# A change to a kernel

A Trainium2 kernel in Tile. Each change is traced through the code before it is run; then its result is given, and at the end why.

## The inputs

From the reference program:

~~~python
D_MODEL = 1024
BATCH = 1
SEQ = 1024
DEPTH = 2
DEC_BATCH = 1
DEC_SEQ = 64
PAST_LEN = 256
CHUNK = 64
Q_BLOCK = 128
N_MEM = 256
MEM_HEADS = 4
MEM_HD = 64
MEM_W = MEM_HEADS * MEM_HD
MIX_W = D_MODEL - MEM_W
RET_HEADS = 6
RET_HD = MIX_W // RET_HEADS
RET_THETA = 10000.0
DIFF_HEADS = 6
DIFF_HD = MIX_W // (2 * DIFF_HEADS)
ROPE_THETA = 500000.0
ROT_DIM = DIFF_HD // 4
D_FF = -(-8 * D_MODEL // (3 * 256)) * 256
ALPHA = (2 * DEPTH) ** 0.25
BETA = (8 * DEPTH) ** -0.25
N_RET = (DEPTH + 1) // 2
N_DIFF = DEPTH // 2
LN_EPS = 1e-5
NEG_INF = -1e30
kernel_name = "chunk_causal_retention_diffattn_memory_encoder_step"
~~~

The reference program's inputs, by name, type and shape:

~~~text
x_prompt: float32 [1, 1024, 1024]
x_sample: float32 [1, 64, 1024]
mem_prompt: float32 [1, 256, 1024]
cache_ret_state: float32 [1, 1, 6, 128, 128]
cache_diff_k: float32 [1, 1, 256, 6, 128]
cache_diff_v: float32 [1, 1, 256, 6, 128]
cache_mem_k: float32 [2, 1, 256, 4, 64]
cache_mem_v: float32 [2, 1, 256, 4, 64]
ret_w_in: float32 [1, 1024, 3328]
ret_gn_g: float32 [1, 768]
diff_w_in: float32 [1, 1024, 2560]
diff_lambda_q1: float32 [1, 64]
diff_lambda_k1: float32 [1, 64]
diff_lambda_q2: float32 [1, 64]
diff_lambda_k2: float32 [1, 64]
diff_subln_g: float32 [1, 128]
w_mem_kv: float32 [2, 1024, 512]
w_o: float32 [2, 1024, 1024]
ln1_g: float32 [2, 1024]
ln1_b: float32 [2, 1024]
w_gate: float32 [2, 1024, 2816]
w_up: float32 [2, 1024, 2816]
w_down: float32 [2, 2816, 1024]
ln2_g: float32 [2, 1024]
ln2_b: float32 [2, 1024]
~~~

## The kernel

This version passes the check below. Parts that the changes do not touch are left out, as marked.

~~~python
import math
from collections import deque
import numpy as np
import concourse.bacc as _bacc
import concourse.bass as bass
import concourse.tile as tile
from concourse import mybir
from concourse.bass_utils import run_bass_kernel_spmd
from concourse.masks import make_identity
F32 = mybir.dt.float32
F32R = mybir.dt.float32r
AF = mybir.ActivationFunctionType
OP = mybir.AluOpType
AX = mybir.AxisListType
D = 1024
# ... lines 16 to 18 left out
KT = D // 128
NM = 256
MH = 4
# ... lines 22 to 24 left out
MIX = HEADS * HD
PAST = 256
CHUNK = 64
DFF = 2816
NFF = DFF // 128
DEPTH = 2
ALPHA = (2 * DEPTH) ** 0.25
EPS = 1e-5
LAM_INIT = 0.8 - 0.6 * math.exp(-0.3)
NEG = -1e30
SETS = ((0, 2, 1, 3, 8), (4, 6, 5, 7))
GROUPS = ((0, 288), (576, 256))
COLS = (32, 160, 320, 448, 576, 704, 832, 960, 0)
# ... lines 38 to 47 stand in the diff
RING_WORDS = 8192
RING_GATE_UP = 7168
SPARE = 6
EXTRA = 6
SPACING = 700
FIRST = 6
LOWLAG = 3000
LNLAG = 2
XTLAG = 1
def steps(text):
    out = []
    for w in text.split():
        op, _, n = w.partition(":")
        out.append((int(n), op))
    return out
STEP = {
    "m": steps("f:3 S:2 T:1 f:2 X:3 S1:2 V:3 f:1 O:4 V2:3 f:8 E:0 S2:2"),
    0: steps("f:3 T:1 S:2 f:1 S1:2 f:2 X:3 V:3 O:4 f:1 f:1 f:1 f:8 E:0 V2:3 S2:2"),
    1: steps("S:2 f:3 X:3 T:1 f:1 f:2 V:3 S1:2 f:1 f:8 E:0 O:4 V2:3 S2:2"),
}
STEP["w"] = STEP[1]
STEP["s"] = steps("S:2 f:3 X:3 f:1 f:2 V:3 S1:2 f:1 T:1 f:8 E:0 O:4 V2:3 S2:2")
RAWS = 2
NT4 = 12
NS2 = 10
def constants():
    f = np.float32
    pos = np.concatenate([np.arange(SEQ), PAST + np.arange(SAMP), np.zeros(64)]).astype(f)
    def angles(theta, rot):
        half = rot // 2
        inv = np.exp(f(-math.log(theta)) * np.arange(half, dtype=f) * f(2.0) / f(rot)).astype(f)
# ... lines 79 to 101 left out
class Weights:
    def __init__(self, kern):
        self.k = kern
        self.raws = []
        self.by_tag = {}
        self.units = []
        self.place = []
        self.slot = {}
        self.done_at = {}
        self.raw = {}
        self.raw_at = {}
        self.next_raw = 0
        self.next_split = 0
# ... lines 115 to 123 left out
        self.low_on_pool = set()
        self.before_split = {}
        self.released = set()
        self.dest = {}
        self.late = {}
        self.wait_xt = set()
    def add_raw(self, loads, tag="raw"):
        j = len(self.raws)
        if j < FIRST:
            tag = "raw" if j < RAWS else "first"
        same = self.by_tag.setdefault(tag, [])
        depth = SPARE if tag == "spare" else RAWS
        before = same[-depth] if tag != "first" and len(same) >= depth else None
# ... lines 137 to 142 stand in the diff
        self.raws.append([load, "own", None, -1, 0])
        self.late[j] = len(self.units)
        return j
    def add_unit(self, cols, raws, src, x=None, after_split=None, after_low=None):
        u = len(self.units)
        self.units.append((cols, raws, src, after_split, after_low))
        for j in raws:
            self.raws[j][3] = u
        if x is None:
            w = 2 * cols
            if self.ptr < RING_GATE_UP < self.ptr + w:
                self.ptr = RING_GATE_UP
# ... lines 155 to 158 left out
            self.place.append(("ring", self.ptr, sorted(before - {-1})))
            self.ptr += w
        else:
            before = {self.x_owner[x]}
            self.x_owner[x] = u
            self.place.append(("extra", x, sorted(before - {-1})))
        return u
    def add(self, loads, cols=512, extra=None, tag="raw"):
        j = self.add_raw(loads, tag)
        return [self.add_unit(cols, [j], lambda e=e: self.raw[j][:, e, :cols], extra[e] if extra else None)
                for e in range(2)][0]
    def emit_raw(self):
        j = self.next_raw
        k = self.k
        loads, tag, _, _, spot = self.raws[j]
        if tag == "own":
            raw = None
            loads()
            loads = []
        elif tag == "spare":
            raw = k.spare(spot)
        elif tag == "raw":
            raw = k.rawp.tile([128, 2, 512], F32, name=f"raw{j}", tag="raw", bufs=RAWS)
        else:
            raw = k.t4([128, 2, 512], name="raw")
        for view, src in loads:
            k.nc.sync.dma_start(view(raw), src)
        self.raw[j] = raw
        self.raw_at[j] = k.pe
        self.next_raw += 1
    def raw_ok(self):
        j = self.next_raw
        if j < FIRST:
# ... lines 192 to 201 stand in the diff
        kind, at, before = self.place[u]
        if kind == "extra" and not self.x_ready:
            return False
        if u in self.wait_xt and not self.k.xt_free:
            return False
        return all(v in self.done_at and self.k.pe - self.done_at[v] >= lag for v in before)
    def storage(self, u):
        kind, at, _ = self.place[u]
        cols = self.units[u][0]
        k = self.k
        if kind == "ring" and at >= RING_GATE_UP:
            return k.ring_end[:, at - RING_GATE_UP:at - RING_GATE_UP + 2 * cols].rearrange("p (a n) -> p a n", a=2)
        if kind == "ring":
            return k.ring[:, at:at + 2 * cols].rearrange("p (a n) -> p a n", a=2)
        if at < 4:
            if at // 2 not in self.x_tiles:
                self.x_tiles[at // 2] = k.h9([128, 2, 2, 512], F32R, "wx")
            return self.x_tiles[at // 2][:, at % 2]
        if at not in self.x_tiles:
            self.x_tiles[at] = k.t4([128, 2, 512], F32R, "wx")
        return self.x_tiles[at]
    def need(self, raws, u):
# ... lines 224 to 229 stand in the diff
            if self.next_raw <= max(raws):
                self.emit_raw()
    def prepare(self, u):
        f = self.before_split.pop(u, None)
        if f:
            self.need(self.units[u][1], u)
            f()
    def emit_split(self):
        u = self.next_split
        k = self.k
        cols, raws, src, after_split, _ = self.units[u]
        self.need(raws, u)
# ... lines 242 to 245 left out
        self.slot[u] = s
        self.next_split += 1
        self.high_at.append(k.pe)
# ... lines 249 to 251 left out
        if u + 1 in self.before_split and (k.xt_free or u + 1 not in self.wait_xt):
            self.prepare(u + 1)
    def emit_low(self):
        u = self.next_low
        s = self.slot[u]
        cols, raws, src, _, after_low = self.units[u]
        e = self.k.nc.gpsimd if cols == 384 or u in self.low_on_pool else self.k.nc.vector
        v = src()
        e.tensor_tensor(s[:, 1], v, s[:, 0].bitcast(F32), op=OP.subtract)
# ... lines 261 to 265 left out
    def pump(self):
# ... lines 267 to 269 left out
        if self.next_low < self.next_split and k.pe - self.high_at[self.next_low] >= LOWLAG:
            self.emit_low()
        u = self.next_split
        if u >= len(self.place) or k.pe - self.last < SPACING:
# ... lines 274 to 276 left out
        j = max(self.units[u][1])
        if j not in self.raw or k.pe - self.raw_at[j] < 3500:
            return
        self.emit_split()
    def get(self, u):
        while self.next_split <= u:
            assert self.free(self.next_split, 0), (u, self.next_split)
            self.emit_split()
        while self.next_low <= u:
            self.emit_low()
        return self.slot[u]
# ... lines 288 to 290 left out
class Kern:
    def __init__(self, tc, ins, outs):
# ... lines 293 to 298 left out
        self.xt_free = False
        self.W = Weights(self)
        self.pending = deque()
    def mm(self, out, l, r, start, stop, n, fp32=False, chain=False):
        self.nc.tensor.matmul(out, l, r, start=start, stop=stop, skip_group_check=chain)
# ... lines 304 to 308 left out
    def s2(self, shape, dt=F32, name="s2"):
        self.cnt = getattr(self, "cnt", 0) + 1
        return self.s2p.tile(shape, dt, name=f"{name}_{self.cnt}", tag="s2", bufs=NS2)
    def t4(self, shape, dt=F32, name="t4"):
        self.cnt = getattr(self, "cnt", 0) + 1
        return self.t4p.tile(shape, dt, name=f"{name}_{self.cnt}", tag="t4", bufs=NT4)
# ... lines 315 to 317 left out
    def sm(self, shape, tag, bufs, dt=F32):
        self.cnt = getattr(self, "cnt", 0) + 1
        return self.smp.tile(shape, dt, name=f"{tag}_{self.cnt}", tag=tag, bufs=bufs)
    def ps(self, shape, tag="A"):
        self.cnt = getattr(self, "cnt", 0) + 1
        return self.psp.tile(shape, F32, name=f"ps{tag}_{self.cnt}", tag=tag, bufs=2)
    def split_h(self, h, src):
        self.nc.scalar.activation(h, src, AF.Copy)
    def split_l(self, l, src, h):
        self.nc.vector.tensor_tensor(l, src, h.bitcast(F32), op=OP.subtract)
# ... lines 328 to 333 left out
    def rows(self, k, part, c, n):
        return self.xt[k // 4][:, k % 4, part, c:c + n]
    def plan_weights(self):
        W = self.W
# ... lines 338 to 340 left out
        def u2(u, a, b):
            return lambda raw: raw[:, u, a:b]
        self.u_kv, self.u_mq, self.u_head, self.u_wo = {}, {}, {}, {}
        self.u_p, self.u_d = {}, {}
        def kv(l):
            src = i["w_mem_kv"][l]
            for k in range(0, KT, 2):
                b = W.add([(lambda raw: raw, src[k * 128:(k + 2) * 128, :].rearrange("(u p) n -> p u n", p=128))])
                for e in range(2):
                    self.u_kv[l, k + e] = (b + e, 0)
        def layer(l):
# ... lines 352 to 354 left out
            for k in range(0, KT, 4):
                b = W.add([(lambda raw: raw.rearrange("p u (e n) -> p (u e) n", e=2),
# ... lines 357 to 359 left out
            for h in range(HEADS):
                for k in range(0, KT, 2):
# ... lines 362 to 364 left out
                    for e in range(2):
                        src = win[(k + e) * 128:(k + e + 1) * 128, :blocks * MIX]
                        src = src.rearrange("p (b n) -> p b n", b=blocks)[:, :, h * 128:(h + 1) * 128]
                        loads.append((lambda raw, e=e: raw[:, e, :blocks * 128].rearrange("p (b n) -> p b n", b=blocks), src))
                    b = W.add(loads, blocks * 128, extra)
# ... lines 370 to 373 left out
            for g in range(len(SETS)):
                for half in range(2):
                    for k in range(0, KT, 2):
                        b = W.add([(lambda raw: raw,
                                    wo[k * 128:(k + 2) * 128, half * 512:(half + 1) * 512].rearrange("(u p) n -> p u n", p=128))])
                        for e in range(2):
                            self.u_wo[l, g, half, k + e] = (b + e, 0)
# ... lines 381 to 389 left out
    def plan_gate_up(self, l):
        W = self.W
        raws, sums = {}, {}
        def raw(name, ff, tag):
            src = self.i[name][l][:, ff * 128:(ff + 1) * 128].rearrange("(k p) n -> p k n", p=128)
            return W.add_raw([(lambda raw: raw.rearrange("p u (k n) -> p (u k) n", k=4), src)], tag)
        def part(ff, which, half):
            return W.raw[raws[ff][which]][:, half, :]
        def combine(ff):
            tt = self.nc.gpsimd.tensor_tensor
            s1, s2 = (self.s2([128, 512], name="sum") for _ in range(2))
            sums[ff] = s1, s2
            tt(s1, part(ff, 1, 0), part(ff, 1, 1), op=OP.add)
            tt(s2, s1, part(ff, 0, 0), op=OP.subtract)
            tt(part(ff, 1, 0), part(ff, 0, 0), part(ff, 1, 0), op=OP.subtract)
        def combine4(ff):
            self.nc.gpsimd.tensor_tensor(sums[ff][1], part(ff, 0, 1), sums[ff][1], op=OP.subtract)
        def first(ff):
            raws[ff] = raw("w_gate", ff, "raw"), raw("w_up", ff, "t4")
            g, u = raws[ff]
            self.u_p[l, ff, 1] = W.add_unit(512, [g, u], lambda: part(ff, 0, 0), after_split=lambda: combine(ff))
        def last(ff):
            g, u = raws[ff]
            self.u_p[l, ff, 3] = W.add_unit(512, [g], lambda: sums[ff][1])
            self.u_p[l, ff, 4] = W.add_unit(512, [u], lambda: part(ff, 1, 1))
        for ff in range(NFF + 1):
            if ff == 1:
                last(0)
            if ff < NFF:
                first(ff)
            if ff > 1:
                last(ff - 1)
            if ff < NFF:
                g, u = raws[ff]
                self.u_p[l, ff, 2] = W.add_unit(512, [g], lambda ff=ff: part(ff, 0, 1))
                self.u_p[l, ff, 6] = W.add_unit(512, [u], lambda ff=ff: sums[ff][1], after_low=lambda ff=ff: combine4(ff))
                self.u_p[l, ff, 7] = W.add_unit(512, [u], lambda ff=ff: part(ff, 1, 0))
# ... lines 427 to 433 stand in the diff
        return self.room[j // 3][:, at:at + 2, :]
    def plan_down(self, l):
        W = self.W
        w = self.i["w_down"][l]
        tt = self.nc.gpsimd.tensor_tensor
        def block(f, odd, half):
# ... lines 440 to 452 stand in the diff
                W.before_split[u] = before
            if p in (3, 2):
                W.low_on_pool.add(u)
# ... lines 456 to 508 stand in the diff
        n = self.ncol(t)
        if halves:
            pts = [self.ps([128, 4, 128], tag) for tag in ("pj", "A")]
        else:
            pt = self.ps([128, KT, 128], "S")
            pts = [pt[:, 0:4], pt[:, 4:8]]
        for k in range(KT):
            self.tr(pts[k // 4][:, k % 4, :n], src[:n, k * 128:(k + 1) * 128], self.ident[:n, :n])
        return pts if halves else pt
    def to_xt(self, t, src, halves=False):
        n = self.ncol(t)
        pt = self.transposed(t, src, halves)
        if t == 8:
            self.XS = self.t4([128, KT, 128], F32R, "XS")
        for e in range(2) if halves else (None,):
            self.put_xt(t, pt[:, :, :n] if e is None else pt[e][:, :, :n], e)
    def put_xt(self, t, pt, half=None):
        n = self.ncol(t)
        if t == 8:
            ks = slice(0, KT) if half is None else slice(4 * half, 4 * half + 4)
# ... lines 529 to 535 left out
        for e in range(2) if half is None else (half,):
            src = pt if half is not None else pt[:, 4 * e:4 * e + 4]
# ... lines 538 to 540 left out
    def own_tiles(self, g):
        if g == 0:
            big = {p: self.h9([128, 2, 4, 288], F32R, f"T{p}") for p in (6, 7)}
            low = [self.t4([128, 3, 288], F32R, "T4") for _ in range(2)]
            last = self.t4([128, 2, 288], F32R, "T4k")
            return big, low, last
        return {p: [self.t4([128, 4, 256], F32R, f"T{p}") for _ in range(2)] for p in (6, 7, 4)}
    def own(self, p, g, part, k, cs):
        t = self.T[g]
        if g == 1:
            return t[p][part][:, k, cs]
        big, low, last = t
        if p != 4:
            return big[p][:, part, k, cs]
        return last[:, part, cs] if k == 3 else low[part][:, k, cs]
    def moving(self, p, g, part, k):
        c, n = GROUPS[g]
        if p in (6, 7, 4):
            return self.own(p, g, part, k, slice(0, n))
        rows, second = {1: (k, 0), 2: (4 + k, 0), 3: (4 + k, 1), 5: (k, 1)}[p]
        return self.rows(rows, part, c + second * n, n)
    def pair(self, ta, tb, X):
# ... lines 563 to 572 left out
        cs = slice(at, at + n)
        y12, y22, t1, t2, t4 = (self.s2([128, 512], name="opd")[:, :4 * n].rearrange("p (k n) -> p k n", k=4)
# ... lines 575 to 577 left out
        nc.vector.tensor_tensor(t1, y12, pa[:, 0:4], op=OP.subtract)
        nc.vector.tensor_tensor(t2, y22, t1, op=OP.subtract)
# ... lines 580 to 583 left out
        nc.vector.tensor_tensor(t4, pa[:, 4:8], t2, op=OP.subtract)
        nc.vector.tensor_tensor(y12, y22, y12, op=OP.subtract)
# ... lines 586 to 591 left out
        for src, p in ((t2, 6), (y12, 7), (t4, 4)):
            for ks in (slice(0, 4),) if p != 4 or g else (slice(0, 3), 3):
                h, l = (self.own(p, g, e, ks, cs) for e in range(2))
                self.split_h(h, src[:, ks])
                self.split_l(l, src[:, ks], h)
    def proj(self, t, n, unit, out, mark):
        c = col(t)
        def piece(k):
            u, off = unit(k)
            s = self.W.get(u)
# ... lines 602 to 611 left out
            if mark and (k == KT - 1 or unit(k + 1)[0] != u):
                self.W.done(u)
        return [lambda k=k: piece(k) for k in range(KT)]
    def merge_sample(self, pj, n):
        tmp = self.s2([64, n], name="mrg")
        self.nc.scalar.activation(tmp, pj[0:64, :n], AF.Copy)
        self.nc.vector.tensor_tensor(tmp, pj[64:128, :n], tmp, op=OP.add)
# ... lines 619 to 623 left out
    def ln_stats(self, t, X):
        nc = self.nc
        n = self.ncol(t)
# ... lines 627 to 631 left out
        nc.vector.tensor_scalar(mv[:n, 2:3], mv[:n, 1:2], EPS, None, op0=OP.add)
        return mv, self.rstd(mv[:n, 2:3], n)
    def ln_apply(self, t, X, g, b, stats, parts=1):
        nc = self.nc
        n = self.ncol(t)
        mv, r = stats
        w = D // parts
        for e in range(parts):
            cs = slice(e * w, (e + 1) * w)
            nc.vector.scalar_tensor_tensor(X[:n, cs], X[:n, cs], mv[:n, 0:1], g[:n, cs], op0=OP.subtract, op1=OP.mult)
            nc.vector.scalar_tensor_tensor(X[:n, cs], X[:n, cs], r[:n], b[:n, cs], op0=OP.mult, op1=OP.add)
    def ln_next(self, q, t, X, g, b, after, parts=1, last=None, lag=1):
        q.append((t, self.ln_stats(t, X[t])))
        while len(q) > (0 if t == last else lag):
            u, st = q.popleft()
            self.ln_apply(u, X[u], g, b, st, parts)
            after(u)
    def load_row(self, src):
        t = self.t4([128, D], name="gb")
        self.nc.sync.dma_start(t, bcast_rows(src, D))
        return t
    def stack_keys(self, ks, pt):
        self.split_h(ks, pt)
        self.nc.vector.tensor_tensor(ks[64:128], pt[64:128], ks[64:128].bitcast(F32), op=OP.subtract)
# ... lines 656 to 659 left out
    def mem_keys(self, ks, kt, dup):
        pt = self.ps([128, MH, 128])
# ... lines 662 to 664 left out
    def mem_cache(self, l):
        nc = self.nc
        ks = self.t4([128, MH, NM], F32R, "KSs")
# ... lines 668 to 670 left out
        for kt in range(2):
# ... lines 672 to 675 left out
            dups.append(d)
# ... lines 677 to 680 left out
    def mem_item(self, l, t, keys, HT):
        nc = self.nc
        n = self.ncol(t)
        s = {}
        def start():
            s["pj"] = self.ps([128, 512], "pj")
            return self.proj(t, 256, lambda k: self.u_mq[l, k], s["pj"][:, :256], t == 8)
        def E():
            src = s["pj"][:, :256] if t < 8 else self.merge_sample(s["pj"], 256)
            s["dup"] = self.s2([128, 512], name="qdup")
            self.dup(s["dup"], src, n, MH)
        def T():
            pt = self.ps([128, MH, 128])
# ... lines 694 to 699 left out
        def S():
            ks = keys[t == 8][0]
            sp = self.ps([128, MH, NM], "S")
            for hd in range(MH):
                self.mm(sp[:n, hd], s["qh"][:, hd, :n], ks[:, hd], True, False, NM)
                self.mm(sp[:n, hd], s["ql"][:, hd, :n], ks[:, hd], False, True, NM)
            s["sp"] = sp
        def S1():
            sp = s["sp"]
            mx = self.sm([128, MH, 3], "mx", 3)
            nc.vector.reduce_max(mx[:n, :, 0], sp[:n], axis=AX.X)
            nc.vector.tensor_scalar(mx[:n, :, 0], mx[:n, :, 0], -0.125, None, op0=OP.mult)
            e = s["e"] = self.h9([128, MH, NM], name="me")
            for hd in range(MH):
                nc.scalar.activation(e[:n, hd], sp[:n, hd], AF.Exp, bias=mx[:n, hd, 0:1], scale=0.125,
# ... lines 715 to 721 left out
        def X():
            pt = self.ps([128, 2, MH, 128], "S")
# ... lines 724 to 729 left out
        def V():
            v = keys[t == 8][1]
            op = self.ps([128, MH, 128])
# ... lines 733 to 739 left out
        return {"start": start, "E": E, "T": T, "S": S, "S1": S1, "S2": S2, "X": X, "V": V}
# ... lines 741 to 746 left out
    def ret_item(self, h, t, hs, HT):
        nc = self.nc
        n = self.ncol(t)
        s = {}
        def start():
# ... lines 752 to 758 left out
            s["pj"] = self.ps([128, 512], "pj")
            return self.proj(t, 512, lambda k: self.u_head[0, h, k], s["pj"], t == 8)
        def E():
# ... lines 762 to 766 left out
            tt = self.s2([128, 512], name="rtt")
# ... lines 768 to 771 left out
            t4 = tt[:n, 256:512].rearrange("p (a b c) -> p a b c", a=2, b=2)
# ... lines 773 to 790 left out
        def S():
            w = s["w"]
            sp = self.ps([128, 128])
            self.mm(sp[:n, :n], w[:, 128:128 + n], w[:, 0:n], True, True, n, fp32=True)
            nc.vector.tensor_tensor(w[:n, 384:384 + n], sp[:n, :n], hs["dm"][:n, :n], op=OP.mult)
        def V():
# ... lines 797 to 848 left out
    def diff_item(self, h, t, hs, HT):
# ... lines 850 to 858 left out
            s["pj"] = self.ps([128, 512], "pj")
# ... lines 860 to 895 left out
        def S():
# ... lines 897 to 902 left out
            for j, (ks, m) in enumerate(chunks):
                sp = self.ps([128, 2, 512], "S")
# ... lines 905 to 946 left out
                pt = self.ps([128, 4, 128], "pj" if q0 else "A")
# ... lines 948 to 956 left out
        def V():
# ... lines 958 to 979 left out
    def mixer(self, l, keys, hooks):
# ... lines 981 to 989 left out
        X = {}
# ... lines 991 to 994 left out
        def get(i, st):
            if 0 <= i < M:
                f = items[i][2].get(st)
                if f:
                    f()
                if st == "O" and items[i][0] == HEADS - 1:
                    self.split_ht(items[i][1], HT)
        for i in range(M):
# ... lines 1003 to 1008 left out
            if kind == "m":
                if t < 8:
                    HT[t] = self.t4([128, KT, 128], name=f"HT{t}")
                else:
                    HT[t] = self.ht8p.tile([128, KT, 64], F32, name=f"HT8_{l}", tag="ht8", bufs=1)
            q = deque(it["start"]())
            def fill(m):
                for _ in range(m):
                    if q:
                        q.popleft()()
            fill(1 if t == 0 else 0)
            late = l == 1 and i > 9 and items[i - 1][1] == 8 and items[i - 1][0] != "w"
            for lag, op in STEP["m" if kind == "m" else "s" if late else "w" if kind == "w" else l]:
                if op == "f":
                    fill(lag)
                else:
                    get(i - lag, op)
                    if op == "O":
                        while self.pending:
                            self.pending.popleft()()
            fill(8)
        return X
    def split_ht(self, t, HT):
        if t == 8:
            self.XS = self.t4([128, KT, 128], F32R, "XS")
        self.put_xt(t, HT[t])
    def x_src(self, l, t):
        n = self.ncol(t)
        if l:
            return self.spill[l, t]
        return self.i["x_prompt"][0, t * 128:(t + 1) * 128, :] if t < 8 else self.i["x_sample"][0]
    def wo_item(self, l, g, t, half, X):
        nc = self.nc
        n = self.ncol(t)
        cs = slice(half * 512, (half + 1) * 512)
        s = {}
        def start():
            if half == 0:
                X[t] = self.t4([128, D], name=f"X{t}")
                nc.sync.dma_start(X[t][:n], self.x_src(l, t))
            s["pj"] = self.ps([128, 512], "pj")
            return self.proj(t, 512, lambda k: self.u_wo[l, g, half, k], s["pj"], t == SETS[g][-1])
        def E():
            pj = s["pj"]
            nc.vector.scalar_tensor_tensor(X[t][:n, cs], X[t][:n, cs], ALPHA, pj[:n], op0=OP.mult, op1=OP.add)
            if t == 8:
                nc.vector.tensor_tensor(X[t][:n, cs], pj[64:128], X[t][:n, cs], op=OP.add)
        return {"start": start, "E": E}
    def wo(self, l, X):
        nc = self.nc
        q = deque()
        g, b = self.load_row(self.i["ln1_g"][l]), self.load_row(self.i["ln1_b"][l])
        self.T = {}
        todo = deque()
        passes = [(0, 1), (1, 0), (1, 1)]
        def after(u):
            nc.gpsimd.dma_start(self.mid[l, u], X[u][:self.ncol(u)])
            if u == 8 or u in (2, 3, 6, 7):
                todo.append((step, lambda: self.pair(8 if u == 8 else u - 2, u, X)))
        step = 0
        for st, half in passes:
            for t in SETS[st]:
                it = self.wo_item(l, st, t, half, X)
# ... lines 1072 to 1074 left out
                if half:
                    self.ln_next(q, t, X, g, b, after, last=SETS[1][-1])
                elif q:
                    u, stt = q.popleft()
                    self.ln_apply(u, X[u], g, b, stt)
                    after(u)
                if todo and todo[0][0] < step:
                    todo.popleft()[1]()
                step += 1
        self.t4_raws = True
        self.pending.extend(f for _, f in todo)
    def gate_up(self, l):
        nc = self.nc
        W = self.W
        tags = ["pj", "A"]
# ... lines 1090 to 1093 left out
        def bank():
            st["i"] += 1
            return self.ps([128, 512], tags[st["i"] % 2])
        def product(ff, p, g, start, last):
            n = w[g]
            u = self.u_p[l, ff, p]
            sl = W.get(u)
            out = s[ff, {1: "c1", 6: "c1", 5: "c1", 3: "c1", 2: "c2", 7: "c3", 4: "c3"}[p], g][:, :n]
            for k in range(4):
                wh, wl = sl[:, 0, k * 128:(k + 1) * 128], sl[:, 1, k * 128:(k + 1) * 128]
                xh, xl = self.moving(p, g, 0, k), self.moving(p, g, 1, k)
                self.mm(out, wh, xh, start and k == 0, False, n, chain=True)
                self.mm(out, wh, xl, False, False, n, chain=True)
                self.mm(out, wl, xh, False, k == 3, n, chain=True)
            if last:
                W.done(u)
# ... lines 1110 to 1113 left out
        def P1(ff, g, last=True):
            s[ff, "c1", g] = bank()
            product(ff, 1, g, True, last)
            nc.scalar.activation(tile(ff, "s1", g), s[ff, "c1", g][:, :w[g]], AF.Copy)
        def P2(ff, g, last=True):
            s[ff, "c2", g] = bank()
            product(ff, 2, g, True, last)
            a = tile(ff, "s1", g)
            nc.vector.tensor_tensor(a, s[ff, "c2", g][:, :w[g]], a, op=OP.add)
            nc.scalar.activation(a, a, AF.Silu)
        def P6(ff, g, last=True):
            product(ff, 6, g, False, last)
            nc.scalar.activation(tile(ff, "s2", g), s[ff, "c1", g][:, :w[g]], AF.Copy)
        def P7(ff, g, last=True):
            if ff == 0:
                s[ff, "c3", g] = bank()
            else:
                if (ff, "S") not in s:
                    s[ff, "S"] = self.ps([128, 2, 512], "S")
                s[ff, "c3", g] = s[ff, "S"][:, g]
            product(ff, 7, g, True, last)
        def P5(ff, g, last=True):
            product(ff, 5, g, False, last)
            a = tile(ff, "s4", g)
            nc.scalar.activation(a, s[ff, "c1", g][:, :w[g]], AF.Copy)
            nc.vector.tensor_tensor(a, s[ff, "c3", g][:, :w[g]], a, op=OP.add)
        def P3(ff, g, last=True):
            product(ff, 3, g, False, last)
# ... lines 1142 to 1144 left out
        def P4(ff, g, last=True):
            product(ff, 4, g, False, last)
            a, b = tile(ff, "s1", g), tile(ff, "s2", g)
            nc.vector.tensor_tensor(b, s[ff, "c3", g][:, :w[g]], b, op=OP.add)
# ... lines 1149 to 1151 left out
        later = deque()
        def store(dst, src):
            later.append([6, dst, src])
        def flush(all=False):
            for x in later:
                x[0] -= 1
            while later and (all or later[0][0] <= 0):
                _, dst, src = later.popleft()
                (nc.gpsimd if dst.dtype == F32R else nc.sync).dma_start(dst, src)
        def stage(i):
            return self.ring_end[:, 512 * i:512 * (i + 1)]
        def operands(ff):
            f, odd = ff // 2, ff % 2
            a, b = s[ff, "s1"], s[ff, "s4"]
            hs = self.sm([128, 128], "hn", 3, F32R)
            for e, x in enumerate((a, b)):
# ... lines 1168 to 1170 left out
            store(self.hs[l, odd, f // 4][:, f % 4, :], hs)
            tt = nc.gpsimd.tensor_tensor
            if not odd:
                store(self.ho[l, 1, f], a)
                tt(stage(0), a, b, op=OP.subtract)
# ... lines 1176 to 1178 left out
            tt(stage(1), b0, b, op=OP.add)
            tt(b0, stage(1), a0, op=OP.subtract)
            tt(a0, a, b0, op=OP.subtract)
            for p, x in ((6, b0), (5, stage(1)), (4, b), (3, a0), (2, a)):
                store(self.ho[l, p, f], x)
        def drain(m=0):
            while len(self.pending) > m:
                self.pending.popleft()()
# ... lines 1187 to 1195 left out
        for ff in range(1, NFF + 1):
# ... lines 1197 to 1201 left out
            for P, f in both:
                if f == 0 and ff == 1:
                    P(0, 1)
                elif f < NFF:
                    for g in range(2):
                        P(f, g, g == 1)
                        flush()
        flush(True)
    def down_start(self, l):
# ... lines 1211 to 1214 left out
        self.load_sample(l, 0, 0)
    def load_h(self, l, i):
        p, f = ORDER[i // NF], i % NF
        raw = self.hraw[i] = self.s2([128, 512], name="hr")
        self.nc.sync.dma_start(raw, self.ho[l, p, f])
    def load_sample(self, l, odd, part):
        x = self.hsam[odd, part] = self.s2([128, 4, 128], F32R, "hs")
        n = min(4, NF - 4 * part)
        self.nc.gpsimd.dma_start(x[:, :n], self.hs[l, odd, part][:, :n])
    def split_op(self, i):
        raw = self.hraw.pop(i)
        if i < 2:
            x = self.t4([128, 2, 512], F32R, "hT")
# ... lines 1228 to 1233 left out
        self.split_h(x[:, 0], raw)
        self.split_l(x[:, 1], raw, x[:, 0])
    def down(self, l):
        nc = self.nc
        W = self.W
        self.new_end(F32R)
        self.xt = None
        self.cnt += 1
        self.room = [self.xtp.tile([128, NF + SPARE, 512], F32, name=f"room{e}_{self.cnt}", tag="xt", bufs=2) for e in range(2)]
        self.xt_free = True
        self.hslots = [self.h9([128, 2, 2, 512], F32R, "hT") for _ in range(2)]
        X = {}
# ... lines 1246 to 1254 stand in the diff
            x = X[t][:, half * 512:(half + 1) * 512]
            if first:
                nc.vector.scalar_tensor_tensor(x, x, ALPHA, ps, op0=OP.mult, op1=OP.add)
            else:
                nc.vector.tensor_tensor(x, ps, x, op=OP.add)
        def take_sample(half, ps, first):
            x = X[8][:64, half * 512:(half + 1) * 512]
            if first:
                nc.vector.scalar_tensor_tensor(x, x, ALPHA, ps[0:64], op0=OP.mult, op1=OP.add)
            else:
                nc.vector.tensor_tensor(x, ps[0:64], x, op=OP.add)
            nc.vector.tensor_tensor(x, ps[64:128], x, op=OP.add)
# ... lines 1267 to 1277 stand in the diff
            s = W.get(self.u_d[l, p, f])
            wh, wl = s[:, 0], s[:, 1]
            h = self.hop[ORDER.index(p) * NF + f]
            c = slice(128 * pair, 128 * pair + 128)
            self.mm(out, h[:, 0, c], wh, start, False, 512, chain=True)
            self.mm(out, h[:, 0, c], wl, False, False, 512, chain=True)
            self.mm(out, h[:, 1, c], wh, False, stop, 512, chain=True)
        def sample(f, odd, unit, out):
            s = W.get(unit)
            x = self.hsam[odd, f // 4][:, f % 4, :]
            self.mm(out, x, s[:, 0], f == 0, False, 512)
            self.mm(out, x, s[:, 1], False, f == NF - 1, 512)
        done = {"load": 2, "split": 0}
        def ahead(i, loads, splits):
            while done["split"] < min(7 * NF, i + splits):
                k = done["split"]
                if done["load"] <= k:
                    self.load_h(l, done["load"])
                    done["load"] += 1
                self.split_op(k)
                done["split"] += 1
            while done["load"] < min(7 * NF, i + loads):
                self.load_h(l, done["load"])
                done["load"] += 1
# ... lines 1302 to 1314 stand in the diff
            if kind == "S":
                out = [self.ps([128, 2, 512], "S") for _ in range(2)]
                return [out[0][:, 0], out[0][:, 1], out[1][:, 0], out[1][:, 1]]
            return [self.ps([128, 512], t) for t in ("pj", "pj", "A", "A")]
        V = None
        ahead(0, 3, 2)
# ... lines 1321 to 1331 stand in the diff
            whole = NF if p != 2 else NF - TAIL
            for f in range(whole):
# ... lines 1334 to 1341 stand in the diff
                        ahead(i, 6, 3)
                    elif pair == 3 and self.pending and p in (3, 2):
                        self.pending.popleft()()
                if sam:
                    sample(f, odd, self.u_d[l, unit, f], sp)
                    if f == NF - 1:
                        take_sample(half, sp, first)
                    if unit != p:
                        W.done(self.u_d[l, unit, f])
                W.done(self.u_d[l, p, f])
        ahead(7 * NF, 7 * NF, 7 * NF)
        for f in range(whole, NF):
            sample(f, odd, self.u_d[l, unit, f], sp)
        take_sample(half, sp, first)
        norm(8)
        for pair in range(4):
            for f in range(whole, NF):
                product(2, f, pair, dps[pair], False, f == NF - 1)
                if pair == 3:
# ... lines 1361 to 1368 stand in the diff
        i = self.i
        const = self.constp
        self.ident = const.tile([128, 128], F32, name="ident")
        mem = []
        for a in range(2):
            m = self.t4([128, D], name="mem")
            nc.sync.dma_start(m, i["mem_prompt"][0, a * 128:(a + 1) * 128, :])
            mem.append(m)
        self.plan_weights()
        make_identity(nc, self.ident)
        for _ in range(FIRST):
            self.W.emit_raw()
        xs = {}
        def load_x(t):
            xs[t] = self.t4([128, D], name=f"x{t}")
            nc.sync.dma_start(xs[t][:self.ncol(t)], self.x_src(0, t))
# ... lines 1385 to 1394 left out
        self.spill = {(1, t): self.drp.tile([self.ncol(t), D], F32, name=f"spill{t}") for t in range(9)}
        self.mid = {(l, t): self.drp.tile([self.ncol(t), D], F32, name=f"mid{l}_{t}") for l in range(DEPTH) for t in range(9)}
        self.ho = {(l, p, f): self.drp.tile([128, 512], F32, name=f"ho{l}_{p}_{f}")
                   for l in range(DEPTH) for p in ORDER for f in range(NF)}
        self.hs = {(l, odd, j): self.drp.tile([128, 4, 128], F32R, name=f"hs{l}_{odd}_{j}")
                   for l in range(DEPTH) for odd in range(2) for j in range(3)}
        mT = [self.h9([128, 4, 2, NM], F32R, "mT") for _ in range(2)]
        for a in range(2):
            pt = self.ps([128, KT, 128], "S")
# ... lines 1404 to 1412 left out
        for l in range(2):
            ks = self.t4([128, MH, NM], F32R, "KSm")
            v = self.s2([128, 2, 256], name="Vm")
            pjs = [self.ps([128, 512], "pj") for _ in range(2)]
            for k in range(KT):
                u, _ = self.u_kv[l, k]
                s = self.W.get(u)
# ... lines 1420 to 1426 left out
                if l == 0 and k % 2 == 1:
                    load_x(k // 2)
            for a in range(2):
# ... lines 1430 to 1432 left out
                rows = slice(a * 128, (a + 1) * 128)
# ... lines 1434 to 1436 left out
            if l == 0:
                keys0 = (ks, v)
                for t in range(4):
                    self.to_xt(t, xs[t])
                    load_x(t + 4)
                load_x(8)
# ... lines 1443 to 1450 left out
        for j, nm in enumerate(("diff_lambda_q1", "diff_lambda_k1", "diff_lambda_q2", "diff_lambda_k2")):
# ... lines 1452 to 1458 left out
        nc.vector.tensor_tensor(self.nlam, ld[:, 1:2], ld[:, 0:1], op=OP.subtract)
        nc.vector.tensor_scalar(self.nlam, self.nlam, -LAM_INIT, None, op0=OP.add)
        for l in range(DEPTH):
            if l == 0:
                kp = keys0
            else:
                ks = self.t4([128, MH, NM], F32R, "KSm")
# ... lines 1466 to 1475 left out
            hooks[3].append(cache)
            hooks[5].append(lambda keys=keys: keys["fin"]())
            for j, f in enumerate(list(self.pending)):
                hooks[1 + j].append(f)
            self.pending.clear()
            X = self.mixer(l, keys, hooks)
# ... lines 1482 to 1485 left out
def build(shapes, out_shapes):
    nc = _bacc.Bacc("TRN2", target_bir_lowering=False, num_devices=1)
    ins = {k: nc.dram_tensor(f"in_{k}_dram", s, F32, kind="ExternalInput").ap() for k, s in shapes.items()}
    outs = [nc.dram_tensor(f"out_{j}_dram", s, F32, kind="ExternalOutput").ap() for j, s in enumerate(out_shapes)]
    with tile.TileContext(nc) as tc:
        kern = Kern(tc, ins, outs)
        with tc.tile_pool(name="const", bufs=1) as kern.constp, \
                tc.tile_pool(name="xt", bufs=1) as kern.xtp, \
                tc.tile_pool(name="ring", bufs=1) as kern.ringp, \
                tc.tile_pool(name="raw", bufs=RAWS) as kern.rawp, \
                tc.tile_pool(name="t4", bufs=NT4) as kern.t4p, \
                tc.tile_pool(name="h9", bufs=2) as kern.h9p, \
                tc.tile_pool(name="ht8", bufs=1) as kern.ht8p, \
                tc.tile_pool(name="s2", bufs=NS2) as kern.s2p, \
                tc.tile_pool(name="sm", bufs=2) as kern.smp, \
                tc.tile_pool(name="ps", bufs=2, space=bass.MemoryType.PSUM) as kern.psp, \
# ... lines 1502 to 1505 left out
def kernel(**inputs):
    arrays = {k: np.asarray(v) for k, v in inputs.items()}
    arrays.update(constants())
    out_shapes = [(1, SEQ, D), (1, SAMP, D), (1, 1, HEADS, HD, HD), (1, 1, HEADS, HD, HD),
# ... lines 1510 to 1514 left out
~~~

## The check

Each version is built for the chip and then run in the instruction-level simulator with its race detector on. The run must end, and the outputs must be finite and agree with the reference within bounds. A version can fail by a data race, a semaphore race, a deadlock, NaN or inf, wrong values, a read of memory that it has not written, or a refusal by the build. The simulator fills memory that was never written with NaN and refuses most reads of bytes that still belong to an earlier tile. Tile gives a tile its slot at its first write; tiles of one tag take their slots in the order in which the code first writes them, while other ready work may be reordered; a deadlock over slots is found when the kernel is built.

## Change 1, to the kernel above

~~~diff
--- before.py
+++ after.py
@@ -38,10 +38,10 @@
 PAIRS = ((0, 2), (1, 3), (4, 6), (5, 7))
 FIRSTS = tuple(a for a, _ in PAIRS)
 SECONDS = tuple(b for _, b in PAIRS)
-ORDER = (1, 7, 6, 5, 4, 3, 2)
+ORDER = (1, 5, 6, 7, 4, 3, 2)
 NF = NFF // 2
-TAKES = {7: ((1, 0, True), (1, 1, True)), 1: ((0, 0, True),), 6: ((1, 0, False),),
-         5: ((0, 1, True), (1, 1, False)), 4: ((1, 0, False),), 3: ((0, 1, False),), 2: ((0, 0, False),)}
+TAKES = {1: ((0, 0, True),), 5: ((0, 1, True), (1, 1, True)), 6: ((0, 1, False), (1, 1, False), (1, 0, True)),
+         7: ((1, 1, False),), 4: ((1, 0, False),), 3: ((0, 1, False),), 2: ((0, 0, False),)}
 TAIL = 5
 def col(t):
     return COLS[t]
@@ -137,6 +137,7 @@
         spot = len(same) % depth
         same.append(j)
         self.raws.append([loads, tag, before, -1, spot])
+        self.late[j] = len(self.units)
         return j
     def add_into(self, load):
         j = len(self.raws)
@@ -192,10 +193,12 @@
             return True
         if j >= len(self.raws) or (self.raws[j][1] == "t4" and not self.k.t4_raws):
             return False
-        if self.raws[j][1] == "spare" and not self.k.xt_free:
+        if self.raws[j][1] == "spare" and not (self.k.xt_free and self.next_split >= self.late[j] - 8):
             return False
         if self.raws[j][1] == "own":
-            return self.k.xt_free and self.next_split >= self.late[j] - 4
+            return self.k.xt_free and self.next_split >= self.late[j] - 8
+        return self.spare_free(j)
+    def spare_free(self, j):
         before = self.raws[j][2]
         return before is None or before in self.released or self.next_low > self.raws[before][3]
     def free(self, u, lag):
@@ -224,6 +227,8 @@
         while self.next_raw <= max(raws):
             while not self.raw_ok():
                 if self.raws[self.next_raw][1] == "own" and self.k.xt_free:
+                    break
+                if self.raws[self.next_raw][1] == "spare" and self.spare_free(self.next_raw):
                     break
                 assert self.next_low < self.next_split, (u, self.next_raw)
                 self.emit_low()
@@ -427,7 +432,7 @@
                 self.u_p[l, ff, 5] = W.add_unit(512, [u], lambda ff=ff: sums[ff][0])
     def chain(self, f):
         return self.room[0][:, f, :]
-    def b11(self, f):
+    def b12(self, f):
         return self.room[1][:, f, :]
     def spare(self, j):
         at = NF + 2 * (j % 3)
@@ -440,13 +445,18 @@
             return w[(2 * f + odd) * 128:(2 * f + odd + 1) * 128, half * 512:(half + 1) * 512]
         def load(v, src):
             return (lambda raw: raw[:, v, :], src)
-        def own(f):
-            return W.add_into(lambda: self.nc.sync.dma_start(self.b11(f), block(f, 0, 0)))
-        def pairs(odd, half):
-            out = {}
-            for f in range(0, NF, 2):
-                out[f] = [load(v, block(f + v, odd, half)) for v in range(min(2, NF - f))]
-            return out
+        def own(f, place, *which):
+            return W.add_into(lambda: self.nc.sync.dma_start(place(f), block(f, *which)))
+        def pairs(odd, half, tag="raw"):
+            made = {}
+            def get(f):
+                if f - f % 2 not in made:
+                    g = f - f % 2
+                    made[g] = W.add_raw([load(v, block(g + v, odd, half)) for v in range(min(2, NF - g))], tag)
+                return made[f - f % 2]
+            return get
+        def part(j, f):
+            return lambda: W.raw[j][:, f % 2, :]
         def unit(p, f, raws, src, before=None, **kw):
             u = self.u_d[l, p, f] = W.add_unit(512, raws, src, **kw)
             if before:
@@ -456,53 +466,45 @@
             if p != 1 or f >= 4:
                 W.wait_xt.add(u)
             return u
-        held = {}
-        todo = pairs(0, 0)
+        def sub(out, a, b):
+            return lambda: tt(out(), a(), b(), op=OP.subtract)
+        own11 = {}
+        first = pairs(0, 0)
         for f in range(NF):
+            c = lambda f=f: self.chain(f)
             if f < 4:
-                if f % 2 == 0:
-                    held[f] = W.add_raw(todo[f])
-                j = held[f - f % 2]
-                unit(1, f, [j], lambda j=j, f=f: W.raw[j][:, f % 2, :])
+                j = first(f)
+                unit(1, f, [j], part(j, f))
             else:
-                held[f] = own(f)
-                unit(1, f, [held[f]], lambda f=f: self.b11(f))
+                own11[f] = own(f, self.chain, 0, 0)
+                unit(1, f, [own11[f]], c)
+                if f < 8:
+                    own11[f - 4] = own(f - 4, self.chain, 0, 0)
         for f in range(NF):
-            if f < 4:
-                held["own", f] = own(f)
-            j = W.add_raw([load(0, block(f, 0, 1)), load(1, block(f, 1, 1))], "spare")
-            def t3(j=j, f=f):
-                c = self.chain(f)
-                raw = W.raw[j]
-                tt(c, raw[:, 1], raw[:, 0], op=OP.subtract)
-                W.released.add(j)
-            unit(7, f, [j], lambda f=f: self.chain(f), t3)
+            c, b = lambda f=f: self.chain(f), lambda f=f: self.b12(f)
+            j = own(f, self.b12, 0, 1)
+            unit(5, f, [j, own11[f]], c, sub(c, b, c))
+            unit(0, f, [j], b)
+        get = pairs(1, 1, "spare")
         for f in range(NF):
-            unit(6, f, [held["own", f] if f < 4 else held[f]], lambda f=f: self.chain(f),
-                 lambda f=f: tt(self.chain(f), self.chain(f), self.b11(f), op=OP.add))
-        todo = pairs(0, 1)
+            c = lambda f=f: self.chain(f)
+            j = get(f)
+            unit(6, f, [j], c, sub(c, part(j, f), c))
+        get = pairs(1, 1, "spare")
         for f in range(NF):
-            if f % 2 == 0:
-                j = W.add_raw(todo[f], "spare")
-            def part(j=j, f=f):
-                return W.raw[j][:, f % 2, :]
-            unit(5, f, [j], lambda f=f: self.b11(f),
-                 lambda f=f, part=part: tt(self.b11(f), part(), self.b11(f), op=OP.subtract))
-            unit(0, f, [j], part)
-        todo = pairs(1, 0)
+            b = lambda f=f: self.b12(f)
+            j = get(f)
+            unit(7, f, [j], b, sub(b, part(j, f), b))
+        get = pairs(1, 0, "spare")
         for f in range(NF):
-            if f % 2 == 0:
-                j = W.add_raw(todo[f], "spare")
-            def part(j=j, f=f):
-                return W.raw[j][:, f % 2, :]
-            unit(4, f, [j], lambda f=f: self.chain(f),
-                 lambda f=f, part=part: tt(self.chain(f), part(), self.chain(f), op=OP.subtract))
+            c = lambda f=f: self.chain(f)
+            j = get(f)
+            unit(4, f, [j], c, sub(c, part(j, f), c))
         for p, odd, half in ((3, 1, 1), (2, 1, 0)):
-            todo = pairs(odd, half)
+            get = pairs(odd, half)
             for f in range(NF):
-                if f % 2 == 0:
-                    j = W.add_raw(todo[f])
-                unit(p, f, [j], lambda j=j, f=f: W.raw[j][:, f % 2, :])
+                j = get(f)
+                unit(p, f, [j], part(j, f))
     def ncol(self, t):
         return 128 if t < 8 else 64
     def transposed(self, t, src, halves):
@@ -1246,9 +1248,11 @@
         lq = deque()
         todo = deque()
         ln = {}
-        def load_x(t):
-            X[t] = self.t4([128, D], name=f"X{t}")
-            nc.gpsimd.dma_start(X[t][:self.ncol(t)], self.mid[l, t])
+        def load_x(t, half):
+            if t not in X:
+                X[t] = self.t4([128, D], name=f"X{t}")
+            cs = slice(half * 512, (half + 1) * 512)
+            nc.sync.dma_start(X[t][:self.ncol(t), cs], self.mid[l, t][:, cs])
         def load_rows():
             ln["g"], ln["b"] = self.load_row(self.i["ln2_g"][l]), self.load_row(self.i["ln2_b"][l])
         def take(t, half, ps, first):
@@ -1267,11 +1271,17 @@
         def after(u):
             n = self.ncol(u)
             if l == DEPTH - 1:
-                q = nc.gpsimd if u in SECONDS else nc.sync
-                q.dma_start(self.o[0][0, u * 128:(u + 1) * 128, :] if u < 8 else self.o[1][0], X[u][:n])
+                dst = self.o[0][0, u * 128:(u + 1) * 128, :] if u < 8 else self.o[1][0]
+                spills.append([2 if u in SECONDS else 0, lambda: nc.sync.dma_start(dst, X[u][:n])])
             else:
-                nc.gpsimd.dma_start(self.spill[l + 1, u], X[u][:n])
                 self.pending.append(lambda: self.to_xt(u, X[u], True))
+                spills.append([2, lambda: nc.gpsimd.dma_start(self.spill[l + 1, u], X[u][:n])])
+        spills = deque()
+        def flush(now=False):
+            for x in spills:
+                x[0] -= 1
+            while spills and (now or spills[0][0] <= 0):
+                spills.popleft()[1]()
         def norm(t, last=None):
             self.ln_next(lq, t, X, ln["g"], ln["b"], after, 2 if l == DEPTH - 1 and last else 1, last)
         def product(p, f, pair, out, start, stop):
@@ -1302,13 +1312,17 @@
         chores = {}
         def chore(p, f, fn):
             chores.setdefault((p, f), []).append(fn)
-        for j, t in enumerate(FIRSTS + (8,) + SECONDS):
-            chore(1, 1 + j, lambda t=t: load_x(t))
-        chore(1, 2, lambda: self.load_sample(l, 0, 1))
-        chore(1, 6, lambda: self.load_sample(l, 0, 2))
+        for j, t in enumerate(FIRSTS + (8,)):
+            chore(1, 4 + j, lambda t=t: load_x(t, 0))
+            chore(5, 2 * j, lambda t=t: load_x(t, 1))
+        for j, t in enumerate(SECONDS):
+            chore(5, 1 + 2 * j, lambda t=t: load_x(t, 1))
+            chore(6, 1 + 2 * j, lambda t=t: load_x(t, 0))
+        for j in (1, 2):
+            self.load_sample(l, 0, j)
         chore(4, 2, load_rows)
         for j in range(3):
-            chore(4, 1 + 3 * j, lambda j=j: self.load_sample(l, 1, j))
+            chore(7, 1 + 3 * j, lambda j=j: self.load_sample(l, 1, j))
         for j, t in enumerate(SECONDS):
             chore(3, 1 + 2 * j, lambda t=t: norm(t))
         def banks(kind):
@@ -1321,11 +1335,12 @@
         for k, p in enumerate(ORDER):
             if p == 1:
                 V = banks("V")
-            dps = V if p in (1, 6, 5) else banks("S")
+            if p != 4:
+                dps = V if p in (1, 6) else banks("S")
             sam = {1: (0, 1, 0, True), 5: (0, 0, 1, True), 3: (1, 3, 1, False), 2: (1, 2, 0, False)}.get(p)
             if sam:
                 odd, unit, half, first = sam
-                sp = self.ps([128, 2, 512], "S")[:, 0] if p in (1, 5) else self.ps([128, 512], "pj")
+                sp = self.ps([128, 2, 512], "S")[:, 0] if p == 1 else self.ps([128, 512], "pj")
             def end(pair):
                 for which, e, fresh in TAKES[p]:
                     take(PAIRS[pair][which], e, dps[pair], fresh)
@@ -1334,8 +1349,9 @@
                 i = k * NF + f
                 for fn in chores.get((p, f), ()):
                     fn()
+                flush()
                 for pair in range(4):
-                    product(p, f, pair, dps[pair], f == 0 and p not in (6, 5), f == NF - 1 and p not in (1, 6))
+                    product(p, f, pair, dps[pair], f == 0 and p not in (6, 4), f == NF - 1 and p not in (1, 7))
                     if f == NF - 1:
                         end(pair)
                     if pair == 1:
@@ -1361,8 +1377,10 @@
                     W.done(self.u_d[l, 2, f])
             end(pair)
             norm(FIRSTS[pair], FIRSTS[3])
+            flush()
             if self.pending:
                 self.pending.popleft()()
+        flush(True)
         self.xt_free = False
     def run(self):
         nc = self.nc
~~~

### Trace

**Step 1. Hunks in order.**
- `ORDER` becomes (1,5,6,7,4,3,2) and `TAKES` is rewritten. Both set which products feed which half of X.
- `add_raw` records `late[j]` for every raw.
- `raw_ok`, the new `spare_free`, and `need`: when spare and own loads may be issued.
- `b11` becomes `b12`, in `room[1]`.
- `plan_down`: new raws, units, and in-place gpsimd sums in `chain` and `b12`.
- `load_x` now loads by half, on the sync queue (tag t4).
- `after` queues its stores in `spills`, issued by `flush`.
- Chores: X halves and `load_sample` (tag s2) move.
- PSUM: `dps` is V for p in (1,6), S for 5, 7, 3 and 2, and kept for 4. `sp` takes S only for p==1, otherwise `pj`. Start and stop flags change.
- `flush()` calls are added at the end of the pair loop, and `flush(True)` after it.

**Step 2. Do the weight sums still give the right operands?** `sub(out, a, b)` is out = a - b. p5: `sub(c, b, c)` gives B12 - B11 = T1. p6: `sub(c, part(j, f), c)` gives B22 - T1 = T2. p7: `sub(b, part(j, f), b)` gives B22 - B12 = T3. p4 gives B21 - T2 = -T4, the same sign as the removed lines. Closures bind through `f=f` and through the arguments of `part` and `sub`. The inner parameter `b` of `sub` shadows nothing that it needs. The operands are correct.

**Step 3. Do the takes add up?** V holds P1 after p1, and row 0 half 0 gets P1. p5 goes fresh to (0,1) and (1,1). p6 continues V without start, so V = P1+P6, and goes to (0,1), (1,1) and fresh to (1,0). p7 starts new banks and goes to (1,1). p4 keeps those banks with start False, so P7 plus P4 with -T4 goes to (1,0). p3 goes to (0,1) and p2 to (0,0). Those are the four blocks of the Winograd form. Start is refused for (6,4) and stop for (1,7), which matches the two continued groups.

**Step 4. Are the in-place buffers rewritten too early?** Unit indices relative to the plan: p1 is 0..10, (5,f) is 11+2f, (0,f) is 12+2f, p6 is 33+f, p7 is 44+f, p4 is 55+f. `chain(10)` is read as unit 10 and rewritten at 31; `chain(0)` is rewritten at 11 and 33; `b12(10)` is read at 32 and rewritten at 54. At 1024 words per unit the 8192-word ring holds eight units, and `free` requires `v in self.done_at` for the old owners, so low splits cannot trail by twenty units. For f<4 p1 reads the raw tile, while `own11[f - 4]` fills `chain` for p5. Each byte has a writer before its reader.

**Step 5. Can `need` reach its assert?** A spare raw's `before` is six spares back, whose last unit is about eleven or twelve units behind, so emitting lows raises `next_low` past it and `spare_free` breaks the loop. Own loads break on `xt_free`. For tag raw, the predecessor's last unit also lies behind u. The printed lines show no assert.

**Step 6. X halves and samples.** p1 loads half 0 of FIRSTS and tile 8 at f=4..8, before the takes at f=10. p5 loads half 1 at f=0,2,..,8 and the SECONDS' half 1 at f=1,3,5,7, before its takes. p6 loads the SECONDS' half 0 before its fresh take. `hsam[0,*]` takes three s2 slots, and at most about six raws lie ahead, against `NS2 = 10`. The odd samples come in p7 and are read in p3. This holds.

**Step 7. PSUM banks, counted by hand.** Pool tags S, pj and A have two slots each: S is [128,2,512] fp32, 4 KiB or two banks; pj and A are one bank each. The total is 4+2+2 = 8 banks, all that the memory has.
- p=1: V takes `("pj", "pj", "A", "A")`, and `sp` takes one S tile, freed by `take_sample`.
- p=5: `dps = V if p in (1, 6) else banks("S")` takes both S tiles. V stays alive, since p6 adds into it. All eight banks are held.
- p=5 sample: `sp = self.ps([128, 2, 512], "S")[:, 0] if p == 1 else self.ps([128, 512], "pj")` asks for a third pj tile. Both pj slots hold `V[0]` and `V[1]`.

Previously p5 ran with `dps = V` and took `sp` from S, so S was free then. Here there is no free bank.

**Step 8. Can the third pj tile get its slot later?** Its first write is `self.mm(out, x, s[:, 0], f == 0, False, 512)` in p5, f=0. A slot comes free only after the last access of `V[0]` or `V[1]`, which is at the earliest the read by `end(pair)` at f=10 of p6. So the p5 sample at f=0 would have to run after all of p6's products for pair 0.

Could other ready work be moved ahead so that p6 finishes first? The sample at f=0 reads unit (0,0), index 12, in the ring. `place` puts down units into the eight ring slots (`unit` passes no `x`). A unit roughly eight indices later, near 20, overwrites that slot, so its split waits for the sample's read. p6 needs units 33..43, and unit 33 and the later ones reuse slots of units such as 14, 16 and 24, which the samples of p5 read too. `sample` at every f writes the same `sp`, so none of them can run before the slot is free. Therefore p6 waits for weight slots, the slots wait for the p5 samples, the samples wait for the pj slot, and the pj slot waits for p6. Reordering does not open this cycle.

**Step 9. Remaining places.** The p5 `dps` S tiles wait only for the p1 sample's take, which is independent of p5. p7's S tiles wait for p5's takes. p3 and p2 take `sp` from pj after V is finished, so those are sound. `spills` are lambdas on the current X tiles and are flushed by `flush(True)` before the end. `spills` is defined after `after` but before any call.

**Step 10. Weighing.** The algebra, the loads and the in-place sums hold. The PSUM count does not: in p5 nine banks are wanted, and the ninth is a pj tile whose release lies in p6, behind work that needs the p5 sample to finish. It is met in the down phase of layer 0 on every schedule. The slot cycle should be found when the kernel is built, before any value is compared. The forecast is a deadlock.

Verdict before the run: it deadlocks (chance of passing: 4 in 100).

### Result

The version deadlocked.

~~~text
DeadlockException: Deadlock detected!
Tile rt_1676_14122 (needed by I-14123, InstDMACopy from kernel.py::860) is waiting for a slot of tag 'rt' of pool 'sm' (bufs=1); all of that tag's slots are held by rt_1661_14017.
Tile pspj_1431_11667 (needed by I-11689, InstMatmult from kernel.py::308) is waiting for a slot of tag 'pj' of pool 'ps' (bufs=2); all of that tag's slots are held by pspj_1406_11392, pspj_1407_11393.
Tile hr_1455_12144 (needed by I-12145, InstDMACopy from kernel.py::1221) is waiting for a slot of tag 's2' of pool 's2' (bufs=10); all of that tag's slots are held by hr_1448_11998, hr_1449_12020, hr_1450_12042, hr_1451_12061, hr_1452_12082, hr_1453_12103, hr_1454_12123, hs_1384_11078, hs_1401_11380, hs_1402_11382.
Tile raw138_12557 (needed by I-12558, InstDMACopy from kernel.py::186) is waiting for a slot of tag 'raw' of pool 'raw' (bufs=2); all of that tag's slots are held by raw136_12316, raw137_12320.
If the tiles on a line above must be live at the same time, raise bufs= for their tag or give some of them another tag.
  line 1530, in kernel: nc = build({k: v.shape for k, v in arrays.items()}, out_shapes)
  line 1508, in build: with tile.TileContext(nc) as tc:
~~~

## Trying a fix

Steps 7 and 8 found this fault. The 'pj' line names it: `pspj_1431_11667` is the p5 sample bank, and `pspj_1406_11392` and `pspj_1407_11393` are `V[0]` and `V[1]`. The repair must sample B12 where a bank is free: in p6, `dps` is `V` and S is idle.

~~~diff
--- before.py
+++ after.py
@@ -469,5 +469,5 @@
         def sub(out, a, b):
             return lambda: tt(out(), a(), b(), op=OP.subtract)
-        own11 = {}
+        own11, own12 = {}, {}
         first = pairs(0, 0)
         for f in range(NF):
@@ -485,5 +485,5 @@
             j = own(f, self.b12, 0, 1)
             unit(5, f, [j, own11[f]], c, sub(c, b, c))
-            unit(0, f, [j], b)
+            own12[f] = j
         get = pairs(1, 1, "spare")
         for f in range(NF):
@@ -491,4 +491,5 @@
             j = get(f)
             unit(6, f, [j], c, sub(c, part(j, f), c))
+            unit(0, f, [own12[f]], lambda f=f: self.b12(f))
         get = pairs(1, 1, "spare")
         for f in range(NF):
@@ -1338,8 +1339,8 @@
             if p != 4:
                 dps = V if p in (1, 6) else banks("S")
-            sam = {1: (0, 1, 0, True), 5: (0, 0, 1, True), 3: (1, 3, 1, False), 2: (1, 2, 0, False)}.get(p)
+            sam = {1: (0, 1, 0, True), 6: (0, 0, 1, True), 3: (1, 3, 1, False), 2: (1, 2, 0, False)}.get(p)
             if sam:
                 odd, unit, half, first = sam
-                sp = self.ps([128, 2, 512], "S")[:, 0] if p == 1 else self.ps([128, 512], "pj")
+                sp = self.ps([128, 2, 512], "S")[:, 0] if p in (1, 6) else self.ps([128, 512], "pj")
             def end(pair):
                 for which, e, fresh in TAKES[p]:
~~~

p5 then holds eight banks and p6 six, and the sample's S tile is read before p7 needs it. Unit (0,f) becomes 23+2f and (7,f) stays 44+f. Preparing (7,f) follows the split of 43+f, which needs 35+f done, so even f=10 has read `b12` first. Chain rewrites keep a similar margin. `hsam[0,*]` lives through p6, before the odd loads of p7. The remaining risk is a fault elsewhere in the change that the deadlock hid. Chance of passing: 77 in 100.

The patched version passed the check.

The run confirms that the deadlock is gone and the outputs agree with the reference in the simulator; the patched version was not run on a chip. The patch cures the fault for the check. It gives up the B12 sample in p5, which moves to p6, and keeps p5's own accumulators. The margins for rewriting `b12` and `chain` were recounted from the printed unit order; the ring placement under them, lines 155 to 158, is left out, and the eight-unit reuse is taken from the word counts. No run tested the hunks alone.

## Why change 1 failed

The rule that decides is that a tile waits for a slot of its own tag, and that a slot comes free only after the last access of the tile in it. The message gives the tag rule; the counts come from the code.

Before the change, p5 ran with `dps = V` and its sample took `sp` from S. The main products therefore opened no banks in p5, and S was free for the sample.

On a chip. The build stops while the instructions are being ordered, so no program exists and nothing reaches a chip.

The trace in hindsight. Steps 7 and 8 decided it, by the right cause.

Step 8 says "unit 33 and the later ones reuse slots of units such as 14, 16 and 24". Unit 33 reuses the slot of 25, which is (5,7), no sample unit. The first p6 unit that meets one is 34, which reuses the slot of 26. The cycle stands.

Step 6's "at most about six raws lie ahead" counts the loads in code order, and `ahead(i, 6, 3)` bears it out. The message lists seven hr and three hs tiles, all ten slots, in the stuck state. The patched version passed with `NS2 = 10` unchanged, so that line was backlog and no second fault. The same holds for the 'rt' and 'raw' lines, whose slot counts the patch leaves alone.

Step 9 says the S tiles "wait only for the p1 sample's take". The second S slot belongs to an earlier tile, likely of `gate_up`.

Step 1 puts `flush()` only at the pair loop; the f loop gains one too.

To carry over. When a reordering keeps one set of PSUM accumulators live across a pass that opens its own, count the live tiles of each tag in that pass, the side product's `sp` included. Then see whether the release lies behind work that needs the missing tile.
